# Reordering at the hand-over from routing to the experts: record writes in the rank step, start-up weight loads on the sync queue, and the weight split of block 1 on the scalar and vector engines

A Trainium2 kernel in raw Bass, reviewed for correctness before it was run.

## The reference

~~~python
import functools
import jax, jax.numpy as jnp
from jax import lax
import numpy as np
D_MODEL = 1024
BATCH = 1
SEQ = 2048
DEPTH = 1
DEC_BATCH = 8
DEC_SEQ = 4
PAST_LEN = 2048
PAGE_SIZE = 128
CHUNK = 128
A_GROUPS = 4
A_WIDTH = D_MODEL // 2
A_GROUP_DIM = A_WIDTH // A_GROUPS
HEAD_DIM = 64
B_HEADS = (D_MODEL // 2) // HEAD_DIM
B_KV_HEADS = 2
B_GROUP = B_HEADS // B_KV_HEADS
WINDOW = 128
ROPE_THETA = 10000.0
N_BRANCH = 2
N_GROUPS = 4
EXPERTS_PER_GROUP = 8
N_EXPERTS = N_GROUPS * EXPERTS_PER_GROUP
TOP_K = 2
EXPERT_HIDDEN = D_MODEL // 4
MOE_BLOCK = 128
EPS = 1e-6
Q_WIDTH = B_HEADS * HEAD_DIM
KV_WIDTH = B_KV_HEADS * HEAD_DIM
PROJ_SPLITS = [A_WIDTH, 2 * A_WIDTH, 2 * A_WIDTH + Q_WIDTH, 2 * A_WIDTH + Q_WIDTH + KV_WIDTH, 2 * A_WIDTH + Q_WIDTH + 2 * KV_WIDTH]
PROJ_COLS = 2 * A_WIDTH + Q_WIDTH + 2 * KV_WIDTH + N_BRANCH * D_MODEL
kernel_name = "gated_parallel_chunkmlp_swa_hmoe_step"
def rms_norm(x, g):
    x32 = x.astype(jnp.float32)
    y = x32 * lax.rsqrt(jnp.mean(x32 * x32, axis=-1, keepdims=True) + EPS)
    return (y * g.astype(jnp.float32)).astype(x.dtype)
def layer_norm(x, g, b):
    x32 = x.astype(jnp.float32)
    mu = jnp.mean(x32, axis=-1, keepdims=True)
    xc = x32 - mu
    y = xc * lax.rsqrt(jnp.mean(xc * xc, axis=-1, keepdims=True) + EPS)
    return (y * g.astype(jnp.float32) + b.astype(jnp.float32)).astype(x.dtype)
def adaln_params(c, w_ada, b_ada):
    m = jax.nn.silu(c) @ w_ada + b_ada
    return [p[:, None, :] for p in jnp.split(m, 6, axis=-1)]
def rope(x, positions):
    half = HEAD_DIM // 2
    inv = jnp.power(jnp.float32(ROPE_THETA), -2.0 * jnp.arange(half, dtype=jnp.float32) / HEAD_DIM)
    ang = positions.astype(jnp.float32)[:, None] * inv[None, :]
    cos = jnp.cos(ang)[:, None, :]
    sin = jnp.sin(ang)[:, None, :]
    x32 = x.astype(jnp.float32)
    x1, x2 = x32[..., :half], x32[..., half:]
    return jnp.concatenate([x1 * cos - x2 * sin, x2 * cos + x1 * sin], axis=-1).astype(x.dtype)
def sink_softmax(s, sink):
    m = jnp.maximum(jnp.max(s, axis=-1, keepdims=True), sink)
    e = jnp.exp(s - m)
    z = jnp.sum(e, axis=-1, keepdims=True) + jnp.exp(sink - m)
    return e / z
def chunk_spatial_gate(u, v_n, w_s, b_s):
    n, l, wd = v_n.shape
    nc = -(-l // CHUNK)
    lp = nc * CHUNK
    vp = jnp.pad(v_n, ((0, 0), (0, lp - l), (0, 0))).reshape(n, nc, CHUNK, A_GROUPS, A_GROUP_DIM)
    w = w_s * jnp.tril(jnp.ones((CHUNK, CHUNK), w_s.dtype))
    mixed = jnp.einsum('gij,ncjgd->ncigd', w, vp) + b_s.T[None, None, :, :, None]
    return u * mixed.reshape(n, lp, wd)[:, :l]
def swa_prompt(q, k, v, sinks):
    n, s_len, _, dh = q.shape
    nb = s_len // WINDOW
    qb = q.reshape(n, nb, WINDOW, B_KV_HEADS, B_GROUP, dh)
    kb = k.reshape(n, nb, WINDOW, B_KV_HEADS, dh)
    vb = v.reshape(n, nb, WINDOW, B_KV_HEADS, dh)
    prev = lambda t: jnp.concatenate([jnp.zeros_like(t[:, :1]), t[:, :-1]], axis=1)
    kk = jnp.concatenate([prev(kb), kb], axis=2)
    vv = jnp.concatenate([prev(vb), vb], axis=2)
    s = jnp.einsum('bnqhgd,bnkhd->bnhgqk', qb, kk).astype(jnp.float32) * (HEAD_DIM ** -0.5)
    qi = jnp.arange(WINDOW)[:, None]
    kj = jnp.arange(2 * WINDOW)[None, :]
    band = (kj >= qi) & (kj <= qi + WINDOW)
    not_first = jnp.arange(nb)[:, None, None] > 0
    valid = band[None] & (not_first | (kj >= WINDOW)[None])
    s = jnp.where(valid[None, :, None, None], s, -jnp.inf)
    sink = sinks.reshape(B_KV_HEADS, B_GROUP).astype(jnp.float32)[None, None, :, :, None, None]
    p = sink_softmax(s, sink)
    o = jnp.einsum('bnhgqk,bnkhd->bnqhgd', p.astype(vv.dtype), vv).reshape(n, s_len, B_HEADS * dh)
    cw = min(WINDOW, s_len)
    return o, k[:, s_len - cw:], v[:, s_len - cw:]
def swa_sample(q, k, v, cache_k, cache_v, sinks):
    n, t_len, _, dh = q.shape
    cw = cache_k.shape[1]
    kk = jnp.concatenate([cache_k.astype(k.dtype), k], axis=1)
    vv = jnp.concatenate([cache_v.astype(v.dtype), v], axis=1)
    qg = q.reshape(n, t_len, B_KV_HEADS, B_GROUP, dh)
    s = jnp.einsum('bqhgd,bkhd->bhgqk', qg, kk).astype(jnp.float32) * (HEAD_DIM ** -0.5)
    q_pos = PAST_LEN + jnp.arange(t_len)
    k_pos = jnp.concatenate([PAST_LEN - cw + jnp.arange(cw), PAST_LEN + jnp.arange(t_len)])
    diff = q_pos[:, None] - k_pos[None, :]
    valid = (diff >= 0) & (diff <= WINDOW)
    s = jnp.where(valid[None, None, None], s, -jnp.inf)
    sink = sinks.reshape(B_KV_HEADS, B_GROUP).astype(jnp.float32)[None, :, :, None, None]
    p = sink_softmax(s, sink)
    o = jnp.einsum('bhgqk,bkhd->bqhgd', p.astype(vv.dtype), vv).reshape(n, t_len, B_HEADS * dh)
    return o, k, v
def hier_route(h, w_rg, b_rg, w_re, b_re):
    lg = (h @ w_rg).astype(jnp.float32) + b_rg.astype(jnp.float32)
    pg = jax.nn.softmax(lg, axis=-1)
    g_sel = jnp.argmax(lg, axis=-1)
    p_top = jnp.take_along_axis(pg, g_sel[:, None], axis=-1)
    le = ((h @ w_re).astype(jnp.float32) + b_re.astype(jnp.float32)).reshape(-1, N_GROUPS, EXPERTS_PER_GROUP)
    le_g = jnp.take_along_axis(le, g_sel[:, None, None], axis=1)[:, 0]
    top_v, top_i = lax.top_k(le_g, TOP_K)
    wts = p_top * jax.nn.softmax(top_v, axis=-1)
    idx = (g_sel[:, None] * EXPERTS_PER_GROUP + top_i).astype(jnp.int32)
    return idx, wts
def routed_experts(h, idx, wts, w_gate, w_up, w_down):
    n, d = h.shape
    a = n * TOP_K
    flat_e = idx.reshape(-1)
    order = jnp.argsort(flat_e).astype(jnp.int32)
    sorted_e = flat_e[order]
    counts = jnp.zeros((N_EXPERTS,), jnp.int32).at[flat_e].add(1)
    padded = (counts + MOE_BLOCK - 1) // MOE_BLOCK * MOE_BLOCK
    pad_end = jnp.cumsum(padded)
    pad_start = pad_end - padded
    seg_start = jnp.cumsum(counts) - counts
    rank = jnp.arange(a, dtype=jnp.int32) - seg_start[sorted_e]
    dest = pad_start[sorted_e] + rank
    n_blocks = -(-a // MOE_BLOCK) + N_EXPERTS
    rows = n_blocks * MOE_BLOCK
    tok_sorted = order // TOP_K
    row_token = jnp.full((rows,), n, jnp.int32).at[dest].set(tok_sorted)
    block_expert = jnp.minimum(jnp.searchsorted(pad_end, jnp.arange(n_blocks, dtype=jnp.int32) * MOE_BLOCK, side='right'), N_EXPERTS - 1)
    h_pad = jnp.concatenate([h, jnp.zeros((1, d), h.dtype)], axis=0)
    xb = h_pad[row_token].reshape(n_blocks, MOE_BLOCK, d)
    def one_group(args):
        xg, e = args
        return (jax.nn.silu(xg @ w_gate[e]) * (xg @ w_up[e])) @ w_down[e]
    yb = lax.map(one_group, (xb, block_expert)).reshape(rows, d)
    y_sorted = yb[dest] * wts.reshape(-1)[order][:, None].astype(h.dtype)
    return jax.ops.segment_sum(y_sorted, tok_sorted, num_segments=n)
def layer_forward(x, c, positions, attn_fn, w_ada, b_ada, norm1_g, w_in, ln_v_g, ln_v_b, w_s, b_s, w_pa, w_pb, w_o, norm2_g, w_rg, b_rg, w_re, b_re, w_gate, w_up, w_down):
    n, l, d = x.shape
    shift1, scale1, gate1, shift2, scale2, gate2 = adaln_params(c, w_ada, b_ada)
    h = rms_norm(x, norm1_g) * (1 + scale1) + shift1
    u, v_a, q, k, v_b, gates = jnp.split(h @ w_in, PROJ_SPLITS, axis=-1)
    u = jax.nn.gelu(u)
    v_n = layer_norm(jax.nn.gelu(v_a), ln_v_g, ln_v_b)
    out_a = chunk_spatial_gate(u, v_n, w_s, b_s)
    q = rope(q.reshape(n, l, B_HEADS, HEAD_DIM), positions)
    k = rope(k.reshape(n, l, B_KV_HEADS, HEAD_DIM), positions)
    v_b = v_b.reshape(n, l, B_KV_HEADS, HEAD_DIM)
    out_b, k_rows, v_rows = attn_fn(q, k, v_b)
    g = jax.nn.sigmoid(gates.astype(jnp.float32)).astype(x.dtype)
    g_a, g_b = jnp.split(g, N_BRANCH, axis=-1)
    merged = g_a * (out_a @ w_pa) + g_b * (out_b @ w_pb)
    x = x + gate1 * (merged @ w_o)
    h2 = (rms_norm(x, norm2_g) * (1 + scale2) + shift2).reshape(n * l, d)
    idx, wts = hier_route(h2, w_rg, b_rg, w_re, b_re)
    y = routed_experts(h2, idx, wts, w_gate, w_up, w_down).reshape(n, l, d)
    x = x + gate2 * y
    return x, k_rows, v_rows, v_n
def setup_inputs(seed: int = 0) -> dict:
    key = jax.random.key(seed)
    ks = jax.random.split(key, 32)
    f32 = jnp.float32
    def nrm(k, shape, scale=1.0):
        return jax.random.normal(k, shape, f32) * scale
    L = DEPTH
    D = D_MODEL
    cw = min(WINDOW, PAST_LEN)
    return {
        'x_prompt': nrm(ks[0], (BATCH, SEQ, D)),
        'x_sample': nrm(ks[1], (DEC_BATCH, DEC_SEQ, D)),
        'cache_k': nrm(ks[2], (L, DEC_BATCH, cw, B_KV_HEADS, HEAD_DIM)),
        'cache_v': nrm(ks[3], (L, DEC_BATCH, cw, B_KV_HEADS, HEAD_DIM)),
        'c_prompt': nrm(ks[4], (BATCH, D)),
        'c_sample': nrm(ks[5], (DEC_BATCH, D)),
        'w_ada': nrm(ks[6], (L, D, 6 * D), 0.5 * D ** -0.5),
        'b_ada': nrm(ks[7], (L, 6 * D), 0.02),
        'norm1_g': 1.0 + nrm(ks[8], (L, D), 0.02),
        'w_in': nrm(ks[9], (L, D, PROJ_COLS), D ** -0.5),
        'ln_v_g': 1.0 + nrm(ks[10], (L, A_WIDTH), 0.02),
        'ln_v_b': nrm(ks[11], (L, A_WIDTH), 0.02),
        'w_s': nrm(ks[12], (L, A_GROUPS, CHUNK, CHUNK), CHUNK ** -0.5),
        'b_s': 1.0 + nrm(ks[13], (L, A_GROUPS, CHUNK), 0.02),
        'attn_sinks': nrm(ks[14], (L, B_HEADS), 0.5),
        'w_pa': nrm(ks[15], (L, A_WIDTH, D), A_WIDTH ** -0.5),
        'w_pb': nrm(ks[16], (L, Q_WIDTH, D), Q_WIDTH ** -0.5),
        'w_o': nrm(ks[17], (L, D, D), D ** -0.5),
        'norm2_g': 1.0 + nrm(ks[18], (L, D), 0.02),
        'w_rg': nrm(ks[19], (L, D, N_GROUPS), D ** -0.5),
        'b_rg': nrm(ks[20], (L, N_GROUPS), 0.01),
        'w_re': nrm(ks[21], (L, D, N_EXPERTS), D ** -0.5),
        'b_re': nrm(ks[22], (L, N_EXPERTS), 0.01),
        'w_gate': nrm(ks[23], (L, N_EXPERTS, D, EXPERT_HIDDEN), D ** -0.5),
        'w_up': nrm(ks[24], (L, N_EXPERTS, D, EXPERT_HIDDEN), D ** -0.5),
        'w_down': nrm(ks[25], (L, N_EXPERTS, EXPERT_HIDDEN, D), EXPERT_HIDDEN ** -0.5),
        'normf_g': 1.0 + nrm(ks[26], (D,), 0.02),
    }
def reference(x_prompt, x_sample, cache_k, cache_v, c_prompt, c_sample, w_ada, b_ada, norm1_g, w_in, ln_v_g, ln_v_b, w_s, b_s, attn_sinks, w_pa, w_pb, w_o, norm2_g, w_rg, b_rg, w_re, b_re, w_gate, w_up, w_down, normf_g):
    xp, xs = x_prompt, x_sample
    pos_p = jnp.arange(xp.shape[1])
    pos_s = PAST_LEN + jnp.arange(xs.shape[1])
    kp_list, vp_list, ks_list, vs_list, cv_list = [], [], [], [], []
    for l in range(DEPTH):
        lw = (w_ada[l], b_ada[l], norm1_g[l], w_in[l], ln_v_g[l], ln_v_b[l], w_s[l], b_s[l], w_pa[l], w_pb[l], w_o[l], norm2_g[l], w_rg[l], b_rg[l], w_re[l], b_re[l], w_gate[l], w_up[l], w_down[l])
        prompt_attn = functools.partial(swa_prompt, sinks=attn_sinks[l])
        sample_attn = functools.partial(swa_sample, cache_k=cache_k[l], cache_v=cache_v[l], sinks=attn_sinks[l])
        xp, kp, vp, _ = layer_forward(xp, c_prompt, pos_p, prompt_attn, *lw)
        xs, k_s, v_s, cv_s = layer_forward(xs, c_sample, pos_s, sample_attn, *lw)
        kp_list.append(kp)
        vp_list.append(vp)
        ks_list.append(k_s)
        vs_list.append(v_s)
        cv_list.append(cv_s)
    y_prompt = rms_norm(xp, normf_g)
    y_sample = rms_norm(xs, normf_g)
    k_prompt = jnp.stack(kp_list)
    v_prompt = jnp.stack(vp_list)
    k_sample = jnp.stack(ks_list)
    v_sample = jnp.stack(vs_list)
    chunk_v_sample = jnp.stack(cv_list)
    return (y_prompt, y_sample, k_prompt, v_prompt, k_sample, v_sample, chunk_v_sample)
_drawn_inputs = setup_inputs
def setup_inputs(seed=0):
    import zlib
    import numpy as np
    out = dict(_drawn_inputs(seed))
    spreads = {}
    factors = {'cache_k': 2.884,
     'norm1_g': 2.69,
     'ln_v_g': 2.686,
     'ln_v_b': 2.755,
     'b_s': 8.0,
     'attn_sinks': 63.882,
     'norm2_g': 5.338,
     'b_rg': 8.0,
     'b_re': 8.0,
     'normf_g': 7.669}
    for name, (base, spread) in spreads.items():
        noise = np.random.default_rng([zlib.crc32(name.encode()), seed]).standard_normal(out[name].shape)
        drawn = base * np.exp(spread * noise) if base else spread * noise
        out[name] = __import__('jax').numpy.asarray(drawn.astype(out[name].dtype))
    for name, factor in factors.items():
        out[name] = (out[name] * factor).astype(out[name].dtype)
    return out
~~~

## The kernel before

This version passed the check below.

Parts that the change does not touch are left out, as marked.

~~~python
from contextlib import ExitStack
import numpy as np
import concourse.bass as bass
from concourse import mybir
F32 = mybir.dt.float32
F32R = mybir.dt.float32r
I32 = mybir.dt.int32
U32 = mybir.dt.uint32
ALU = mybir.AluOpType
ACT = mybir.ActivationFunctionType
AX_X = mybir.AxisListType.X
P = 128
D = 1024
KD = D // P
SEQ = 2048
PAST = 2048
DEC_B, DEC_T = 8, 4
MS = DEC_B * DEC_T
NT = SEQ // P
TOKENS = SEQ + MS
AW = 512
GROUPS_A = 4
HD = 64
NH = 8
NKV = 2
NC = NH // NKV
WIN = 128
N_GROUPS, PER_GROUP = 4, 8
NE = N_GROUPS * PER_GROUP
EH = 256
HALF = HD // 2
EPS = 1e-6
MIX_COLS = 2 * AW + NH * HD + 2 * NKV * HD
GATE_A, GATE_B = MIX_COLS, MIX_COLS + D
MASKED = -1.0e30
REGION = (TOKENS + P - 1) // P * P
MAX_BLOCKS = (2 * TOKENS + NE * P) // P
TABLE = (NE + 1) * REGION + P
ROUTE_STEPS = 18
RING = 4
# ... lines 41 to 50 left out
def constants():
    inv = np.power(10000.0, -2.0 * np.arange(HALF) / HD).astype(np.float32)
    pos = np.concatenate([np.arange(SEQ), np.tile(PAST + np.arange(DEC_T), DEC_B)]).astype(np.float32)
# ... lines 54 to 75 left out
def program(nc, a, outs):
    stack = ExitStack()
    with stack:
        def dram(name, shape, dt=F32):
            return nc.dram_tensor(name, shape, dt).ap()
# ... lines 81 to 91 left out
        kept = {
            "counts": stack.enter_context(nc.sbuf_tensor("expert_counts", [P, NE], F32)),
            "ident": stack.enter_context(nc.sbuf_tensor("identity", [P, P], F32)),
            "c_t": stack.enter_context(nc.sbuf_tensor("silu_c_T", [P, KD, 1 + DEC_B], F32)),
# ... lines 96 to 105 left out
def tools(nc, ctx):
    def sb(name, shape, dt=F32):
        return ctx.enter_context(nc.sbuf_tensor(name, shape, dt))
# ... lines 109 to 113 left out
    def sem(name):
        used.append(nc.alloc_semaphore(name))
# ... lines 116 to 120 left out
def banks(nc, ctx, name):
    return [ctx.enter_context(nc.psum_tensor(f"{name}{n}", [P, 512], F32)) for n in range(8)]
# ... lines 123 to 127 left out
def sweep_mixers(nc, a, s, kept, outs):
    k_prompt, v_prompt, k_sample, v_sample, chunk_v = outs[2:]
    with ExitStack() as ctx:
# ... lines 131 to 134 left out
        with nc.sbuf_tensor("w_mix_raw", [P, KD, MIX_COLS], F32) as w_raw:
            pass
        w_lo = sb("w_mix_lo", [P, KD, MIX_COLS], F32R)
        with nc.sbuf_tensor("w_ada_slices", [P, KD - 1, 2 * D], F32) as w_ada:
# ... lines 139 to 205 left out
        S = NT
        R = 1 + DEC_B
# ... lines 208 to 218 left out
        HQ = NKV * NC * DEC_T
# ... lines 220 to 226 left out
        def _(sp):
# ... lines 228 to 234 left out
            for j in range(4):
                rows = slice(32 * j, 32 * j + R)
                sp.dma_start(ada[rows, :], a["b_ada"][0:1, j * 512:(j + 1) * 512].to_broadcast([R, 512])).then_inc(bias_in, 16)
                if j >= 2:
                    sp.dma_start(gains[rows, :], a["norm1_g"][0:1, (j - 2) * 512:(j - 1) * 512].to_broadcast([R, 512])).then_inc(bias_in, 16)
            for k in range(KD):
                sp.dma_start(w_raw[:, k, :], a["w_in"][0, k * P:(k + 1) * P, 0:MIX_COLS]).then_inc(raw_in[k], 16)
            sp.dma_start(rope[:, :], a["rope"][0:P, :]).then_inc(rope_in, 16)
            sp.dma_start(ws[:, :, :], a["w_s"][0].rearrange("g i j -> i g j")).then_inc(const_in, 16)
            sp.dma_start(ln[:, 0, :], a["ln_v_g"][0:1, :].to_broadcast([P, AW])).then_inc(const_in, 16)
            sp.dma_start(ln[:, 1, :], a["ln_v_b"][0:1, :].to_broadcast([P, AW])).then_inc(const_in, 16)
            sp.dma_start(mask[:, :, :], a["mask"].rearrange("p (n k) -> p n k", n=2)).then_inc(const_in, 16)
            sp.dma_start(sink[:, :], a["attn_sinks"][0:1, :].to_broadcast([P, NH])).then_inc(const_in, 16)
            with nc.allow_non_contiguous_dma(reason="a few small transposed vectors, once"):
                sp.dma_start(bs[:, :], a["b_s"][0].rearrange("g i -> i g")).then_inc(const_in, 16)
# ... lines 250 to 252 left out
            def sample_constants():
# ... lines 254 to 258 left out
                for n, part in enumerate((SCALE1, SHIFT1)):
                    sp.dma_start(mod_s[:, n, :], s["ada"][1:1 + DEC_B, part * D:(part + 1) * D].unsqueeze(1)
                                 .to_broadcast([DEC_B, DEC_T, D])).then_inc(sample_in, 16)
                sp.dma_start(mask_s[:, :], a["mask_s"]).then_inc(sample_in, 16)
                with nc.allow_non_contiguous_dma(reason="a few small transposed vectors, once"):
                    for g in range(GROUPS_A):
                        sp.dma_start(bs_s[:, g:g + 1], a["b_s"][0, g:g + 1, 0:DEC_T].unsqueeze(2)
                                     .to_broadcast([DEC_B, DEC_T, 1])).then_inc(sample_in, 16)
                    by_head = a["attn_sinks"].rearrange("o (h x) -> (o h) x", x=1)
                    for b in range(4):
                        for g in range(NKV):
                            at = b * HQ + g * NC * DEC_T
                            for j in range(2):
                                sp.dma_start(sink_s[at:at + NC * DEC_T, j:j + 1],
                                             by_head[g * NC:(g + 1) * NC, :].unsqueeze(1).to_broadcast([NC, DEC_T, 1])).then_inc(sample_in, 16)
            def stores(i, m):
                sp.wait_ge(lo_ready, i + 1)
# ... lines 276 to 507 left out
        def _(dve):
# ... lines 509 to 704 left out
            dve.wait_ge(smp_dve, 12)
            nc.vector.tensor_tensor(s_rows, s_rows, tiny[:, 48:50].unsqueeze(2).to_broadcast([P, 2, P + DEC_T]), ALU.mult).then_inc(smp_dve, 1)
            dve.wait_ge(smp_scored, 2)
            nc.vector.tensor_copy(pT_s, ps[4][:, 0:256]).then_inc(smp_dve, 1)
# ... lines 709 to 881 left out
def gate_a(nc, a, s, kept, sem, ps, weights, shared):
    with ExitStack() as ctx:
        sb = lambda name, shape, dt=F32: ctx.enter_context(nc.sbuf_tensor(name, shape, dt))
        w, raw, raw_in, raw_hi, raw_lo, raw_used, sample_T, quarter = weights
        Q = D // 4
        KW = KD + 8
# ... lines 888 to 891 left out
        R = 1 + DEC_B
        PARTS = (GATE1, SHIFT2, SCALE2, GATE2)
# ... lines 894 to 910 left out
        def on_sync(sp):
# ... lines 912 to 932 left out
            for j, part in enumerate(PARTS):
                sp.dma_start(sums[32 * j:32 * j + R, :], a["b_ada"][0:1, part * D:(part + 1) * D].to_broadcast([R, D])).then_inc(bias_in, 16)
            load_ada(1, 0, 1)
            load(3, 1)
# ... lines 937 to 942 left out
            scale2 = slice(32 * PARTS.index(SCALE2), 32 * PARTS.index(SCALE2) + R)
            sp.dma_start(gain[scale2, :], a["norm2_g"][0:1, :].to_broadcast([R, D])).then_inc(bias_in, 16)
            load(NT, 0)
            sp.wait_ge(ada_rows, 8)
# ... lines 947 to 1116 left out
def gate_b(nc, a, s, kept, sem, ps, weights, shared, small, ready, early):
    with ExitStack() as ctx:
        sb = lambda name, shape, dt=F32: ctx.enter_context(nc.sbuf_tensor(name, shape, dt))
        KW = 2 * KD
        w, raw, raw_in, raw_hi, raw_lo, raw_used, sample_T, quarter = weights
        Q = D // 4
# ... lines 1123 to 1139 left out
        FILL = 3 * TABLE // (2 * P)
# ... lines 1141 to 1178 left out
        def on_sync(sp):
# ... lines 1180 to 1223 left out
            for n, part in enumerate((GATE1, SCALE2, SHIFT2)):
                sp.dma_start(mods[:, n, :], s["ada"][0:1, part * D:(part + 1) * D].to_broadcast([P, D])).then_inc(const_in, 16)
            load_h(2)
            sp.wait_ge(shared["stored_ma"][0], 16 * (NT // 2 + 1))
            sp.wait_ge(shared["stored_pb"][0], 16 * (NT // 2 + 1))
            for n, part in enumerate((GATE1, SCALE2, SHIFT2)):
                for j in range(4):
                    cols = slice(part * D + j * Q, part * D + (j + 1) * Q)
                    sp.dma_start(mods_s[j * MS:(j + 1) * MS, n, :],
                                 s["ada"][1:1 + DEC_B, cols].unsqueeze(1).to_broadcast([DEC_B, DEC_T, Q])).then_inc(const_in, 16)
            load_m(2)
            stores(0, MS)
# ... lines 1236 to 1245 left out
        def on_gpsimd(pool):
# ... lines 1247 to 1254 left out
            pool.dma_start(wr[:, :, N_GROUPS:], a["w_re"][0].rearrange("(k p) c -> p k c", p=P)).then_inc(tables_in, 16)
            pool.dma_start(rb[:, 0:N_GROUPS], a["b_rg"][0:1, :].to_broadcast([P, N_GROUPS])).then_inc(tables_in, 16)
            pool.dma_start(rb[:, N_GROUPS:], a["b_re"][0:1, :].to_broadcast([P, NE])).then_inc(tables_in, 16)
            pool.dma_start(small[:, :], a["small"]).then_inc(tables_in, 16)
            pool.dma_start(before[:, :], a["before"]).then_inc(tables_in, 16)
            pool.wait_ge(setup, 5)
# ... lines 1261 to 1274 left out
            def scatter(i, m):
                wait_apart(pool, slot_ready, i + 1, passed)
                at, row = (slots_l, rec_l) if is_last(i) else (slots, rec)
                for k in range(2):
                    pool.indirect_dma_start(out=s["table"], out_offset=bass.IndirectOffsetOnAxis(ap=at[0:m, k:k + 1], axis=0),
                                            in_=row[0:m, k, :], in_offset=None).then_inc(scattered, 16)
            rms(0, MS)
            rms(1, P)
# ... lines 1283 to 1290 left out
        def on_scalar(act):
# ... lines 1292 to 1302 left out
            def split(i, m, first=False):
# ... lines 1304 to 1306 left out
                for n in range(2):
                    at = slice(n * 512, (n + 1) * 512)
                    last = nc.scalar.copy(mT[0][:, at], ps[2 + n][:, :]) if m == P else None
                (last or nc.scalar.copy(mT_s, ps[2][:, 0:Q])).then_inc(mT_hi, 1)
            def square(i, m):
                act.wait_ge(x1_ready, i + 1)
# ... lines 1313 to 1351 left out
        def on_vector(dve):
# ... lines 1353 to 1357 left out
            def constants_ready():
# ... lines 1359 to 1362 left out
                nc.vector.tensor_scalar(mods_s[:, 0, :], mods_s[:, 0, :], 0.5, None, ALU.mult).then_inc(gate1_halved, 1)
                nc.vector.tensor_scalar(idf[:, :], small[:, 40:41], float(NT * P), None, ALU.add).then_inc(gate1_halved, 1)
                nc.vector.tensor_reduce(quarters[:, 0:MS], kept["ident"][:, :].rearrange("p (j r) -> p r j", j=4), AX_X, ALU.add).then_inc(quartered, 1)
                dve.wait_ge(quartered, 1)
                nc.vector.tensor_copy(quarters[:, MS:].rearrange("p (j r) -> p j r", j=3),
                                      quarters[:, 0:MS].unsqueeze(1).to_broadcast([P, 3, MS])).then_inc(quartered, 1)
                dve.wait_ge(gate1_halved, 3)
            def gate(i, m, first=False):
# ... lines 1371 to 1404 left out
            def route(i, m, between=None):
# ... lines 1406 to 1417 left out
                nc.vector.tensor_scalar(r[0:m, 40:44], lg, gm, None, ALU.subtract).then_inc(g_diff, 1)
                step(nc.vector.scalar_tensor_tensor(out=pr, in0=lg, scalar=gm, in1=small[0:m, 32:36], op0=ALU.is_equal, op1=ALU.mult))
                step(nc.vector.tensor_reduce(pm, pr, AX_X, ALU.max))
                step(nc.vector.tensor_scalar(oh, pr, pm, None, ALU.is_equal))
                step(nc.vector.tensor_tensor(r[0:m, 64:96].rearrange("p (g e) -> p g e", g=N_GROUPS), le.rearrange("p (g e) -> p g e", g=N_GROUPS),
                                             oh.unsqueeze(2).to_broadcast([m, N_GROUPS, PER_GROUP]), ALU.mult))
                step(nc.vector.tensor_reduce(r[0:m, 96:104], r[0:m, 64:96].rearrange("p (g e) -> p e g", g=N_GROUPS), AX_X, ALU.add))
                if between is not None:
                    between()
                step(nc.vector.tensor_tensor(r[0:m, 60:64], oh, small[0:m, 36:40], ALU.mult))
                step(nc.vector.tensor_reduce(r[0:m, 38:39], r[0:m, 60:64], AX_X, ALU.add))
                step(nc.vector.max(r[0:m, 104:112], r[0:m, 96:104]))
                nc.vector.tensor_tensor(r[0:m, 49:50], r[0:m, 105:106], r[0:m, 104:105], ALU.subtract).then_inc(v_diff, 1)
                step(nc.vector.max_index(idx8[0:m, :], r[0:m, 104:112], r[0:m, 96:104]))
                step(nc.vector.tensor_copy(r[0:m, 112:114], idx8[0:m, 0:2]))
                step(nc.vector.scalar_tensor_tensor(out=r[0:m, 114:116], in0=r[0:m, 38:39].to_broadcast([m, 2]), scalar=float(PER_GROUP),
                                                    in1=r[0:m, 112:114], op0=ALU.mult, op1=ALU.add))
                e1, e2 = r[0:m, 114:115], r[0:m, 115:116]
                oh1, oh2, both = r[0:m, 128:160], r[0:m, 160:192], r[0:m, 192:224]
                step(nc.vector.tensor_scalar(oh1, small[0:m, 0:NE], e1, None, ALU.is_equal))
                step(nc.vector.tensor_scalar(oh2, small[0:m, 0:NE], e2, None, ALU.is_equal))
                nc.vector.tensor_tensor(both, oh1, oh2, ALU.add).then_inc(chosen, 1)
                dve.wait_ge(v_exp, i + 1)
                dve.wait_ge(g_exp, i + 1)
                step(nc.vector.scalar_tensor_tensor(out=r[0:m, 116:117], in0=r[0:m, 50:51], scalar=1.0, in1=r[0:m, 48:49], op0=ALU.add, op1=ALU.mult))
                step(nc.vector.reciprocal(r[0:m, 118:119], r[0:m, 116:117]))
                step(nc.vector.tensor_tensor(r[0:m, 119:120], r[0:m, 118:119], r[0:m, 50:51], ALU.mult))
                c.all()
            def rank(i, m):
                oh1, oh2 = r[0:m, 128:160], r[0:m, 160:192]
                c = Count(i, 9)
                def step(instruction):
                    instruction.then_inc(k_step, 1)
                    dve.wait_ge(k_step, c.next())
                dve.wait_ge(ranked, i + 1)
                step(nc.vector.tensor_tensor(r[0:m, 224:256], ps[2][0:m, 0:NE], kept["counts"][0:m, :], ALU.add))
                nc.vector.tensor_tensor(kept["counts"][:, :], kept["counts"][:, :], ps[2][:, 32:32 + NE], ALU.add).then_inc(counted, 1)
                step(nc.vector.tensor_tensor(oh1, oh1, r[0:m, 224:256], ALU.mult))
                step(nc.vector.tensor_tensor(oh2, oh2, r[0:m, 224:256], ALU.mult))
                step(nc.vector.tensor_reduce(r[0:m, 120:122], r[0:m, 128:192].rearrange("p (k e) -> p k e", k=2), AX_X, ALU.add))
                at, row = (slots_l, rec_l) if is_last(i) else (slots, rec)
                if not isinstance(i, int) or 0 < i < NT:
                    dve.wait_ge(scattered, i * 32)
                step(nc.vector.scalar_tensor_tensor(out=r[0:m, 122:124], in0=r[0:m, 114:116], scalar=float(REGION), in1=r[0:m, 120:122],
                                                    op0=ALU.mult, op1=ALU.add))
                step(nc.vector.tensor_copy(row[0:m, :, 0], idf[0:m, :].to_broadcast([m, 2])))
                step(nc.vector.scalar_tensor_tensor(out=row[0:m, :, 1], in0=idf[0:m, :].to_broadcast([m, 2]), scalar=2.0,
                                                    in1=small[0:m, 36:38], op0=ALU.mult, op1=ALU.add))
                step(nc.vector.tensor_copy(row[0:m, :, 2].bitcast(F32), r[0:m, 118:120]))
                step(nc.vector.tensor_copy(idf[:, :], small[:, 40:41]) if m == MS else nc.vector.tensor_scalar(idf[:, :], idf[:, :], float(P), None, ALU.add))
                nc.vector.tensor_copy(at[0:m, :], r[0:m, 122:124]).then_inc(slot_ready, 1)
                c.all()
            low(range(KD))
            gate(0, MS, True)
            gate(1, P)
            low(range(KD, KW))
            constants_ready()
            residual(0, MS, mods_s)
            def frame(i, m=P, m1=P, m2=P, before=P):
                if m1:
                    split(i + 1)
                    norm(i, m, mods if m == P else mods_s)
                else:
                    route(i - 1, before, lambda: norm(i, m, mods))
                if m1 and before:
                    route(i - 1, before)
                if m2:
                    gate(i + 2, m2)
                if m1 and not m2:
                    residual(i + 1, m1, mods)
                if before:
                    rank(i - 1, before)
                if m1 and m2:
                    residual(i + 1, m1, mods)
# ... lines 1492 to 1499 left out
        def on_tensor(pe):
# ... lines 1501 to 1539 left out
            def turn_m(i, m):
                pe.wait_ge(merged, i + 1)
                if not isinstance(i, int) or i > 2:
                    pe.wait_ge(counted, i - 2)
                turn(i, m, mb, 2, m_turned)
# ... lines 1545 to 1569 left out
            def rank(i, m):
                pe.wait_ge(chosen, i + 1)
                pe.wait_ge(mT_lo, min(i + 2, NT) if isinstance(i, int) else i + 2)
                nc.tensor.matmul(ps[2][0:m, 0:NE], before[0:m, 0:m], r[0:m, 192:224], start=True, stop=True)
                nc.tensor.matmul(ps[2][:, 32:32 + NE], ones[0:m, :], r[0:m, 192:224], start=True, stop=True).then_inc(ranked, 1)
# ... lines 1575 to 1606 left out
GU = KD * 2 * EH
DOWN = 2 * D
def load_gate_up(sp, a, ring, e, slot, done):
    ww = ring[:, slot * GU:(slot + 1) * GU].rearrange("p (k c) -> p k c", k=KD)
    one = lambda t: t[0, bass.ds(e, 1), :, :].rearrange("o (k p) h -> p (o k) h", p=P)
    sp.dma_start(ww[:, :, 0:EH], one(a["w_gate"])).then_inc(done, 16)
    sp.dma_start(ww[:, :, EH:], one(a["w_up"])).then_inc(done, 16)
def load_down(sp, a, ring, e, slot, done):
    ww = ring[:, slot * DOWN:(slot + 1) * DOWN].rearrange("p (k c) -> p k c", k=2)
    sp.dma_start(ww, a["w_down"][0, bass.ds(e, 1), :, :].rearrange("o (k p) d -> p (o k) d", p=P)).then_inc(done, 16)
# ... lines 1617 to 1627 left out
def gate_places(nc):
    with ExitStack() as ctx:
        split, raws = [], []
        for m in ("gate", "out"):
            with nc.sbuf_tensor(f"w_{m}_raw", [P, KD, D], F32) as w_raw:
                raws.append(w_raw)
            lo, hi = [ctx.enter_context(nc.sbuf_tensor(f"w_{m}_{n}", [P, KD, D], F32R)) for n in ("lo", "hi")]
            split.append((hi, lo))
        sample_T = ctx.enter_context(nc.sbuf_tensor("sample_T", [P, 2 * KD, MS], F32))
        h_parts = ctx.enter_context(nc.sbuf_tensor("h_parts", [P, 2, 2 * D], F32R))
        return raws, split, sample_T, h_parts
def gate_slices(a):
    for k in range(KD):
        yield a["w_in"][0, k * P:(k + 1) * P, GATE_A:GATE_A + D]
    for k in range(4):
        yield a["w_pa"][0, k * P:(k + 1) * P, :]
def list_blocks(nc, kept, sem, ps, small, ready):
    ni, n, zero, ends, ends_i, m, f, lists, rest = kept["lists"]
    step_done, listed, moved = sem("l_step"), sem("l_listed"), sem("l_moved")
    def on_vector(dve):
# ... lines 1648 to 1674 left out
        step(nc.vector.tensor_copy(lists[:, :], ps[7][0:1, 0:3 * P]))
        nc.vector.tensor_scalar(lists[:, 0:P], lists[:, 0:P], RING - 1, None, ALU.bitwise_and).then_inc(ready["lists"], 1)
    def on_tensor(pe):
        pe.wait_ge(listed, 1)
# ... lines 1679 to 1681 left out
    return lists, ends_i, rest, on_vector, on_tensor
def late_rows(ring, spare):
    slot = lambda n: ring[:, n * GU:(n + 1) * GU].rearrange("p (k d) -> p k d", d=D)
    gates = [slot(1)[:, k, :] for k in range(3)]
    rows = [slot(n)[:, k, :] for n in (0, 2, 3) for k in range(4)] + [spare[:, k, :] for k in range(NT + 1 - 12)]
    return (lambda at, m: rows[at][0:m, :]), gates
def experts(nc, a, s, kept, sb, sem, ps, ring, downs, listing, ready, outs):
    lists, ends, rest_cell = listing
    HG = GU // 2
# ... lines 1691 to 1699 left out
    idx = sb("row_tokens", [P, 4, 3], I32)
    rec = sb("row_records", [P, 5, 2], I32)
    w_in, d_in = ready["w_in"], ready["d_in"]
    w_ready, d_ready = sem("e_w_ready"), sem("e_down_ready")
    idx_in, x_in = [sem(f"e_idx_in{n}") for n in range(4)], (sem("e_x_in0"), sem("e_x_in1"))
# ... lines 1705 to 1711 left out
    NB, NX, NS = 4, 8, 12
    g_in, out_stored, late_in = [sem(f"c_pairs_in{k}") for k in range(NB)], sem("c_stored"), [sem(f"c_x1_in{k}") for k in range(2)]
    paired, weighted, summed = sem("c_paired"), sem("c_weighted"), sem("c_summed")
    sumsq, mean, root, done = sem("c_sumsq"), sem("c_mean"), sem("c_root"), sem("c_done")
    xc, (gate, gate_s, gf) = late_rows(ring, ready["spare_rows"])
    sq = ring[:, GU + 3 * D:GU + 4 * D]
    pair = [downs[:, n * DOWN:(n + 1) * DOWN].rearrange("p (k d) -> p k d", k=2) for n in range(3)] + [xg[:, :, :]]
    t, minus_half = ready["rms"], kept["half"]
    def pairs(sp, i, m):
# ... lines 1721 to 1725 left out
    PAIRS = MAX_BLOCKS // 2
    QUADS = MAX_BLOCKS // 4
    LAST = 4
    TOTAL, REST = 3, 4
    half = lambda slot: 1 if slot == LAST else slot % 2
    weight = lambda slot: rec[:, slot, 1:2].bitcast(F32)
    def listed(eng, field, b):
        if field == TOTAL:
            return eng.value_load(ends[0:1, NE - 1:NE], min_val=NE, max_val=MAX_BLOCKS)
        if field == REST:
            return eng.value_load(rest_cell[:, :], min_val=NE // 2 - 1, max_val=PAIRS - 1)
        at = field * P + b
        ap = lists[0:1, at:at + 1] if isinstance(at, int) else lists[0:1, bass.ds(at, 1)]
        return eng.value_load(ap, min_val=(0, 1, 0)[field], max_val=(RING - 1, NE, TABLE - P)[field])
    def on_sync(sp):
        def arrived(slot, times):
            sp.wait_ge(w_in[slot], times * 32)
            sp.sem_inc(w_ready, 1)
        def down_arrived(slot, times):
            sp.wait_ge(d_in[slot], times * 16)
            sp.sem_inc(d_ready, 1)
        def last_block(at):
            return sp.value_load(ends[0:1, at:at + 1] if isinstance(at, int) else ends[0:1, bass.ds(at, 1)], min_val=1, max_val=MAX_BLOCKS)
        sp.wait_ge(ready["o_done"], NT + 1)
        for e in range(2):
            load_down(sp, a, downs, e, e, d_in[e])
        for e in range(2, RING):
            load_gate_up(sp, a, ring, e, e, w_in[e])
            load_down(sp, a, downs, e, e, d_in[e])
        for e in range(2):
            arrived(e, 1)
            down_arrived(e, 1)
        assert RING == 4
        sp.wait_ge(ready["lists"], 1)
        def next_down(n, older):
            wait_apart(sp, down, last_block(n - RING - 2), passed)
            load_down(sp, a, downs, n - 2, older, d_in[older])
        def expert(g, slot, first=False):
            n, older = g * RING + slot, (slot - 2) % RING
            arrived(older, g + slot // 2)
            if not first or slot >= 2:
                down_arrived(slot, g)
            wait_apart(sp, w_lo, last_block(n - RING) * 2, passed)
            load_gate_up(sp, a, ring, n, slot, w_in[slot])
            if not first or slot >= 2:
                next_down(n, older)
        for par in range(2):
            wait_apart(sp, x_in[par], 16, passed)
        for slot in range(RING):
            expert(1, slot, first=True)
        with sp.Fori(2, NE // RING) as g:
            for slot in range(RING):
                expert(g, slot)
        for slot in range(2):
            arrived(slot + 2, NE // RING)
            down_arrived(slot, NE // RING)
            next_down(NE + slot, slot + 2)
        for slot in (2, 3):
            down_arrived(slot, NE // RING)
        x1, gates = late_rows(ring, ready["spare_rows"])
        for n, e in ((0, NE - 4), (1, NE - 2)):
            wait_apart(sp, w_lo, last_block(e) * 2, passed)
            for k in range(4):
                at = 4 * n + k
                sp.dma_start(x1(at, P), s["x1"][at * P:(at + 1) * P, :]).then_inc(x1_in, 16)
            if n == 0:
                wait_apart(sp, w_lo, last_block(NE - 3) * 2, passed)
                sp.dma_start(gates[0], s["ada"][0:1, GATE2 * D:].to_broadcast([P, D])).then_inc(gates_in, 16)
                sp.dma_start(gates[1][0:MS, :], s["ada"][1:1 + DEC_B, GATE2 * D:].unsqueeze(1)
                             .to_broadcast([DEC_B, DEC_T, D])).then_inc(gates_in, 16)
                sp.dma_start(gates[2], a["normf_g"].unsqueeze(0).to_broadcast([P, D])).then_inc(gates_in, 16)
        rest, total = listed(sp, REST, 0), listed(sp, TOTAL, 0)
        wait_apart(sp, w_lo, rest * 4 + 8, passed)
# ... lines 1799 to 1814 left out
    def on_gpsimd(pool):
# ... lines 1816 to 1825 left out
        def scatter(b, slot):
            wait_apart(pool, y_out, b + 1, passed)
            pool.indirect_dma_start(out=s["y2"], out_offset=bass.IndirectOffsetOnAxis(ap=rec[:, slot, 0:1].bitcast(U32), axis=0),
                                    in_=y[:, half(slot), :], in_offset=None,
                                    bounds_check=2 * TOKENS - 1, oob_is_err=False).then_inc(stored[half(slot)], 16)
# ... lines 1831 to 1859 left out
    def on_scalar(act):
        def tokens(b, slot):
            row = listed(act, 2, b)
            act.dma_start(idx[:, slot, :], s["table"][bass.ds(row, P), :]).then_inc(idx_in[slot], 16)
        def records(b, slot):
            row = listed(act, 2, b)
            act.dma_start(rec[:, slot, :], s["table"][bass.ds(row, P), 1:3]).then_inc(rec_in[slot], 16)
        def turned(b, slot):
            par = slot % 2
            act.wait_ge(x_turned, b + 1)
            if not isinstance(b, int) or b > 1:
                act.wait_ge(gu, b - 1)
            for n in range(2):
                last = nc.scalar.copy(xT[par][0][:, 4 * n:4 * n + 4, :], ps[n][:, :].rearrange("p (k m) -> p k m", m=P))
            last.then_inc(xT_hi, 1)
            tokens(b + 4, slot)
        def weights(b, par, parts=(0, 1)):
            slot = listed(act, 0, b)
            if 0 in parts:
                need = listed(act, 1, b)
                act.wait_ge(w_ready, need)
                if not isinstance(b, int) or b > 1:
                    act.wait_ge(gu, b - 1)
            for n in parts:
                nc.scalar.copy(wg[par][0][:, n * HG:(n + 1) * HG], ring[:, bass.ds(slot * GU + n * HG, HG)]).then_inc(w_hi, 1)
        def silu(b, par):
            act.wait_ge(gu, b + 1)
            nc.scalar.activation(th[:, :], ps[2 + par][:, 0:EH], ACT.Tanh, scale=0.5).then_inc(tanhed, 1)
        def hidden(b, par):
            act.wait_ge(h_turned, b + 1)
            if not isinstance(b, int) or b > 0:
                act.wait_ge(down, b)
            nc.scalar.activation(hT[0][:, :], ps[4][:, 0:P], ACT.Copy, scale=0.5)
            nc.scalar.activation(hT_rest[:, :], ps[4][:, P:2 * P], ACT.Copy, scale=0.5).then_inc(hT_ready, 1)
        def down_high(b):
            need, slot = listed(act, 1, b), listed(act, 0, b)
            act.wait_ge(d_ready, need)
            if not isinstance(b, int) or b > 0:
                act.wait_ge(down, b)
            nc.scalar.copy(wd[0][:, :], downs[:, bass.ds(slot * DOWN, D)]).then_inc(d_hi, 1)
        def weigh(b, slot, landed, before):
            act.wait_ge(down, b + 1)
            if before is not None:
                act.wait_ge(stored[half(slot)], before)
            act.wait_ge(rec_in[slot], landed)
            for n in range(2):
                last = nc.scalar.activation(y[:, half(slot), n * 512:(n + 1) * 512], ps[5 + n][:, :], ACT.Copy, scale=weight(slot))
            last.then_inc(y_out, 1)
        act.wait_ge(ready["o_done"], NT + 1)
        act.wait_ge(w_ready, 1)
        for n in range(2):
            nc.scalar.copy(wg[0][0][:, n * HG:(n + 1) * HG], ring[:, n * HG:(n + 1) * HG]).then_inc(w_hi, 1)
        act.wait_ge(ready["lists"], 1)
        act.wait_ge(ready["scattered"], 32 * (NT + 1))
        for n in range(4):
            tokens(n, n)
        for n in range(2):
            records(n, n)
        weights(1, 1)
        turned(0, 0)
        silu(0, 0)
        turned(1, 1)
        weights(2, 0)
        hidden(0, 0)
        down_high(0)
        total = listed(act, TOTAL, 0)
        def step(b, slot, landed, before):
            par = slot % 2
            silu(b, par)
            turned(b + 1, (slot + 1) % 4)
            weights(b + 2, par, (0,))
            weigh(b - 1, (slot - 1) % 4, landed, before)
            hidden(b, par)
            down_high(b)
            weights(b + 2, par, (1,))
            records(b + 1, (slot + 1) % 4)
        step(1, 1, 16, None)
        step(2, 2, 16, None)
        step(3, 3, 16, 16)
        with act.Fori(1, QUADS) as q:
            with act.If(q * 4 < total):
                step(q * 4, 0, q * 16, q * 32 - 16)
                step(q * 4 + 1, 1, q * 16 + 16, q * 32)
# ... lines 1943 to 1966 left out
    def on_vector(dve):
        def turned(b, par):
# ... lines 1969 to 1972 left out
            last.then_inc(xT_lo, 1)
        def weights(b, par, parts=(0, 1)):
            slot = listed(dve, 0, b)
            for n in parts:
                at = slice(n * HG, (n + 1) * HG)
                dve.wait_ge(w_hi, b * 2 + 1 + n)
                nc.vector.tensor_tensor(wg[par][1][:, at], ring[:, bass.ds(slot * GU + n * HG, HG)], wg[par][0][:, at].bitcast(F32),
                                        ALU.subtract).then_inc(w_lo, 1)
        def silu(b, par):
            dve.wait_ge(tanhed, b + 1)
            nc.vector.scalar_tensor_tensor(out=th[:, :], in0=th[:, :], scalar=1.0, in1=ps[2 + par][:, 0:EH],
                                           op0=ALU.add, op1=ALU.mult).then_inc(silued, 1)
            dve.wait_ge(silued, b + 1)
            nc.vector.tensor_tensor(h[:, :], ps[2 + par][:, EH:2 * EH], th[:, :], ALU.mult).then_inc(h_ready, 1)
        def down_low(b):
            slot = listed(dve, 0, b)
            dve.wait_ge(d_hi, b + 1)
            nc.vector.tensor_tensor(wd[1][:, :], downs[:, bass.ds(slot * DOWN, D)], wd[0][:, :].bitcast(F32), ALU.subtract).then_inc(d_lo, 1)
        def hidden_low(b):
            dve.wait_ge(hT_ready, b + 1)
            nc.vector.scalar_tensor_tensor(out=hT[1][:, :], in0=ps[4][:, 0:P], scalar=0.5, in1=hT[0][:, :].bitcast(F32),
                                           op0=ALU.mult, op1=ALU.subtract).then_inc(hT_lo, 1)
        def step(b, par):
            silu(b, par)
            turned(b + 1, 1 - par)
            weights(b + 1, 1 - par, (1,))
            weights(b + 2, par, (0,))
            hidden_low(b)
            down_low(b)
        for n in range(2):
            at = slice(n * HG, (n + 1) * HG)
            dve.wait_ge(w_hi, 1 + n)
            nc.vector.tensor_tensor(wg[0][1][:, at], ring[:, at], wg[0][0][:, at].bitcast(F32), ALU.subtract).then_inc(w_lo, 1)
        turned(0, 0)
        weights(1, 1)
        silu(0, 0)
        turned(1, 1)
        weights(2, 0, (0,))
        hidden_low(0)
        down_low(0)
        total = listed(dve, TOTAL, 0)
        step(1, 1)
        step(2, 0)
        step(3, 1)
        with dve.Fori(1, QUADS) as q:
            with dve.If(q * 4 < total):
                step(q * 4, 0)
                step(q * 4 + 1, 1)
                with dve.If(q * 4 + 2 < total):
                    step(q * 4 + 2, 0)
                    step(q * 4 + 3, 1)
        weights(listed(dve, REST, 0) * 2 + 3, 1, (1,))
        def add(i, m):
            k, rows = i % NB, gate if i < NT else gate_s
            dve.wait_ge(paired, i + 1)
            for h in range(2):
                at = slice(h * 512, (h + 1) * 512)
                last = nc.vector.tensor_tensor(pair[k][0:m, 0, at], ps[2 * k + h][0:m, :], rows[0:m, at], ALU.mult)
            last.then_inc(weighted, 1)
# ... lines 2032 to 2048 left out
    def on_tensor(pe):
        ident = kept["ident"]
        pe.wait_ge(ready["lists"], 1)
        def turn(b, par, n):
            pe.wait_ge(x_in[par], n * 16 + 16)
            if not isinstance(b, int) or b > 0:
                pe.wait_ge(xT_lo, b)
            for k in range(KD):
                last = nc.tensor.transpose(ps[k // 4][:, (k % 4) * P:(k % 4 + 1) * P], xg[:, par, k * P:(k + 1) * P], ident[:, :])
            last.then_inc(x_turned, 1)
        def gate_up(b, par):
            pe.wait_ge(w_lo, b * 2 + 1)
            pe.wait_ge(xT_lo, b + 1)
            if not isinstance(b, int) or b > 1:
                pe.wait_ge(h_ready, b - 1)
            for k in range(KD):
# ... lines 2065 to 2070 left out
        def turn_h(b, par):
            pe.wait_ge(h_ready, b + 1)
            if not isinstance(b, int) or b > 0:
                pe.wait_ge(hT_lo, b)
            for k in range(2):
                last = nc.tensor.transpose(ps[4][:, k * P:(k + 1) * P], h[:, k * P:(k + 1) * P], ident[:, :])
            last.then_inc(h_turned, 1)
        def out(b, par):
            slot = listed(pe, 0, b)
            pe.wait_ge(d_lo, b + 1)
            pe.wait_ge(hT_lo, b + 1)
            if not isinstance(b, int) or b > 0:
                pe.wait_ge(y_out, b)
            for n in range(2):
                at = slice(n * 512, (n + 1) * 512)
                three(nc.tensor, ps[5 + n][:, :], (hT[0][:, :], hT[1][:, :]), (wd[0][:, at], wd[1][:, at]), True, False)
                last = nc.tensor.matmul(ps[5 + n][:, :], hT_rest[:, :], downs[:, bass.ds(slot * DOWN + D + n * 512, 512)], start=False, stop=True)
            last.then_inc(down, 1)
        def step(b, par, n):
# ... lines 2090 to 2129 left out
def finish(nc, a, s, kept, outs):
    with ExitStack() as ctx:
# ... lines 2132 to 2143 left out
        with ExitStack() as gates:
            gates.enter_context(nc.sbuf_tensor("place_of_gates", [P, 4 * KD * D + 2 * KD * MS], F32))
# ... lines 2146 to 2154 left out
        with nc.sbuf_tensor("late_x1", [P, NT + 1 - 12, D], F32) as ready["spare_rows"]:
# ... lines 2156 to 2187 left out
_INS = ["x_prompt", "x_sample", "cache_k", "cache_v", "c_prompt", "c_sample", "w_ada", "b_ada", "norm1_g", "w_in", "ln_v_g",
        "ln_v_b", "w_s", "b_s", "attn_sinks", "w_pa", "w_pb", "w_o", "norm2_g", "w_rg", "b_rg", "w_re", "b_re", "w_gate", "w_up",
        "w_down", "normf_g"]
_OUTS = [(1, SEQ, D), (DEC_B, DEC_T, D), (1, 1, WIN, NKV, HD), (1, 1, WIN, NKV, HD), (1, DEC_B, DEC_T, NKV, HD),
         (1, DEC_B, DEC_T, NKV, HD), (1, DEC_B, DEC_T, AW)]
def kernel(**inputs):
# ... lines 2194 to 2199 left out
    for n, v in arrays.items():
        a[n.split("_", 1)[1]] = nc.dram_tensor(n, v.shape, mybir.dt.from_np(v.dtype), kind="ExternalInput").ap()
    outs = [nc.dram_tensor(f"out_{i}", shape, F32, kind="ExternalOutput").ap() for i, shape in enumerate(_OUTS)]
# ... lines 2203 to 2206 left out
~~~

## The change

The change shortens the gap between the last routing tile and the first expert matmul. In `rank`, the record fields that do not depend on the rank matmul are written before the wait on `ranked`, so they overlap with the tensor engine. The sync queue holds back the weights of experts 2 and 3 until the first two token gathers have landed, which keeps the DMA engines free for those gathers. The scalar and vector engines split the weights of block 1 into high and low parts while the scatter and the gathers are still under way.

~~~diff
--- before.py
+++ after.py
@@ -1448,24 +1448,24 @@
                 c = Count(i, 9)
                 def step(instruction):
                     instruction.then_inc(k_step, 1)
                     dve.wait_ge(k_step, c.next())
+                at, row = (slots_l, rec_l) if is_last(i) else (slots, rec)
+                if not isinstance(i, int) or 0 < i < NT:
+                    dve.wait_ge(scattered, i * 32)
+                step(nc.vector.tensor_copy(row[0:m, :, 0], idf[0:m, :].to_broadcast([m, 2])))
+                step(nc.vector.scalar_tensor_tensor(out=row[0:m, :, 1], in0=idf[0:m, :].to_broadcast([m, 2]), scalar=2.0,
+                                                    in1=small[0:m, 36:38], op0=ALU.mult, op1=ALU.add))
+                step(nc.vector.tensor_copy(row[0:m, :, 2].bitcast(F32), r[0:m, 118:120]))
+                step(nc.vector.tensor_copy(idf[:, :], small[:, 40:41]) if m == MS else nc.vector.tensor_scalar(idf[:, :], idf[:, :], float(P), None, ALU.add))
                 dve.wait_ge(ranked, i + 1)
                 step(nc.vector.tensor_tensor(r[0:m, 224:256], ps[2][0:m, 0:NE], kept["counts"][0:m, :], ALU.add))
                 nc.vector.tensor_tensor(kept["counts"][:, :], kept["counts"][:, :], ps[2][:, 32:32 + NE], ALU.add).then_inc(counted, 1)
                 step(nc.vector.tensor_tensor(oh1, oh1, r[0:m, 224:256], ALU.mult))
                 step(nc.vector.tensor_tensor(oh2, oh2, r[0:m, 224:256], ALU.mult))
                 step(nc.vector.tensor_reduce(r[0:m, 120:122], r[0:m, 128:192].rearrange("p (k e) -> p k e", k=2), AX_X, ALU.add))
-                at, row = (slots_l, rec_l) if is_last(i) else (slots, rec)
-                if not isinstance(i, int) or 0 < i < NT:
-                    dve.wait_ge(scattered, i * 32)
                 step(nc.vector.scalar_tensor_tensor(out=r[0:m, 122:124], in0=r[0:m, 114:116], scalar=float(REGION), in1=r[0:m, 120:122],
                                                     op0=ALU.mult, op1=ALU.add))
-                step(nc.vector.tensor_copy(row[0:m, :, 0], idf[0:m, :].to_broadcast([m, 2])))
-                step(nc.vector.scalar_tensor_tensor(out=row[0:m, :, 1], in0=idf[0:m, :].to_broadcast([m, 2]), scalar=2.0,
-                                                    in1=small[0:m, 36:38], op0=ALU.mult, op1=ALU.add))
-                step(nc.vector.tensor_copy(row[0:m, :, 2].bitcast(F32), r[0:m, 118:120]))
-                step(nc.vector.tensor_copy(idf[:, :], small[:, 40:41]) if m == MS else nc.vector.tensor_scalar(idf[:, :], idf[:, :], float(P), None, ALU.add))
                 nc.vector.tensor_copy(at[0:m, :], r[0:m, 122:124]).then_inc(slot_ready, 1)
                 c.all()
             low(range(KD))
             gate(0, MS, True)
@@ -1748,11 +1748,8 @@
             return sp.value_load(ends[0:1, at:at + 1] if isinstance(at, int) else ends[0:1, bass.ds(at, 1)], min_val=1, max_val=MAX_BLOCKS)
         sp.wait_ge(ready["o_done"], NT + 1)
         for e in range(2):
             load_down(sp, a, downs, e, e, d_in[e])
-        for e in range(2, RING):
-            load_gate_up(sp, a, ring, e, e, w_in[e])
-            load_down(sp, a, downs, e, e, d_in[e])
         for e in range(2):
             arrived(e, 1)
             down_arrived(e, 1)
         assert RING == 4
@@ -1770,8 +1767,11 @@
             if not first or slot >= 2:
                 next_down(n, older)
         for par in range(2):
             wait_apart(sp, x_in[par], 16, passed)
+        for e in range(2, RING):
+            load_gate_up(sp, a, ring, e, e, w_in[e])
+            load_down(sp, a, downs, e, e, d_in[e])
         for slot in range(RING):
             expert(1, slot, first=True)
         with sp.Fori(2, NE // RING) as g:
             for slot in range(RING):
@@ -1909,14 +1909,14 @@
         act.wait_ge(w_ready, 1)
         for n in range(2):
             nc.scalar.copy(wg[0][0][:, n * HG:(n + 1) * HG], ring[:, n * HG:(n + 1) * HG]).then_inc(w_hi, 1)
         act.wait_ge(ready["lists"], 1)
+        weights(1, 1)
         act.wait_ge(ready["scattered"], 32 * (NT + 1))
         for n in range(4):
             tokens(n, n)
         for n in range(2):
             records(n, n)
-        weights(1, 1)
         turned(0, 0)
         silu(0, 0)
         turned(1, 1)
         weights(2, 0)
@@ -2002,10 +2002,10 @@
         for n in range(2):
             at = slice(n * HG, (n + 1) * HG)
             dve.wait_ge(w_hi, 1 + n)
             nc.vector.tensor_tensor(wg[0][1][:, at], ring[:, at], wg[0][0][:, at].bitcast(F32), ALU.subtract).then_inc(w_lo, 1)
+        weights(1, 1)
         turned(0, 0)
-        weights(1, 1)
         silu(0, 0)
         turned(1, 1)
         weights(2, 0, (0,))
         hidden_low(0)
~~~

## The check

The check is the build for the chip, then a run in the instruction-level simulator with its race detector on. The run must end, and the outputs must be finite and agree with the reference within bounds. The ways it can end:

A. it passes
B. a data race: two accesses to the same memory (SBUF, PSUM or DRAM) that nothing orders, a PSUM bank conflict among them
C. a semaphore race: a wait that different increments can meet, or an increment or clear that is not ordered with a wait and can change what the wait sees
D. deadlock or hang: instructions wait on each other for ever, whether the build finds the cycle, the simulator stops, or the run times out
E. NaN or inf turns up in an output or on the way
F. wrong values: finite, but they differ from the reference by more than the check allows
G. a read of memory that was never written or still holds another tile's data, or an access out of bounds
H. the build refuses the kernel: no space, an operand or instruction that the hardware rules do not allow, or a check of the builder such as low-precision accumulation
I. the chip stops the program with an error

## The review, before the run

**`rank` in `gate_b`.** There are nine `step` calls before and after, so `Count(i, 9)` still holds.
- The moved writes read `idf`, `small` and `r[0:m, 118:120]`. The last is finished by waited steps in `route`.
- `row` is reused only after `dve.wait_ge(scattered, i * 32)`, which moves with the writes. For `i == NT` the separate `rec_l` and `slots_l` are used.
- `idf` is advanced after both of its readers, each one waited for.
- `counted` now follows the `scattered` wait. Scatter `i-1` itself waits only for `slot_ready` of the previous rank, and no cycle appears in the code shown.
- The reads of `ps[2]` still follow `ranked`.

**Sync queue.** The loads into slots 2 and 3 now follow the two `x_in` waits.
- `arrived(0, 1)` and `arrived(1, 1)` come earlier and raise `w_ready` to 2.
- `TOTAL` has a minimum of `NE`, which suggests at least one block per expert. Block 1 then belongs to expert 0 or 1, and its `need` is at most 2.
- The scalar engine can therefore finish `weights(1, 1)`, issue `tokens`, and let the gathers raise `x_in`.
- `expert(1, 0)` then waits for `w_in[2]`, whose load has been issued by that point. Block 2 may need `w_ready` 3 and gets it there. No deadlock found.

**Scalar engine.** `weights(1, 1)` follows `act.wait_ge(ready["lists"], 1)`, so its two `listed` reads are ordered. The table is still read only after `scattered`. Its `w_hi` increments 3 and 4 keep their place after 1 and 2.

**Vector engine.** This place deserves the least trust. `weights(1, 1)` now runs before `turned(0, 0)`, and its first line is `slot = listed(dve, 0, b)`. That is a `value_load` of `lists[0:1, 1:2]`.

Those bytes are written by the last instruction of `list_blocks`, also on the vector engine: `nc.vector.tensor_scalar(lists[:, 0:P], ..., ALU.bitwise_and).then_inc(ready["lists"], 1)`. The sync, scalar and tensor engines wait on `ready["lists"]`. No such wait by the vector engine appears in the code shown.

Between write and load, the only vector waits shown are `dve.wait_ge(w_hi, 1 + n)`, for values 1 and 2. The scalar engine raises both before its own wait on `lists`; they depend on `o_done` and `w_ready`. They say nothing about the write. The two `wg[0]` subtractions raise `w_lo`, which the vector engine does not wait for. The wait for `w_hi` 3 would carry the order through the scalar engine, but it stands after `slot` is loaded.

Before the change, `turned(0, 0)` came first. It depends on the scalar engine's `xT` copy, made after that engine's `lists` wait, so the load was ordered indirectly. The move removes that.

Program order on one engine does not cover this. The Trainium skill's VectorE page says that a same-engine read after write needs a semaphore. The kernel follows the same rule through `step`, `quartered` and `silued`. A register load by the sequencer can also run ahead of work queued on the datapath.

The stale value would probably be harmless. Before the mask the cell holds the expert number, 0 or 1, and `& 3` leaves it unchanged. The race detector judges order, not values, so it should still report the pair.

**Second doubt.** `wg[1]` was formerly written after `scattered` on the scalar engine, and on the vector engine after the first transposed copy. It is now written earlier. If its place overlaps a `gate_b` buffer that a scatter or store still reads, that is a race too. The allocation is not shown.

**Numerics and shapes.** No operand, dtype or arithmetic changes. PSUM use is unchanged.

Chances: A 13%, B 76%, C 3%, D 4%, E 0.5%, F 1.5%, G 1%, H 0.5%, I 0.5%.

Forecast: B

## The result

The version failed with a data race.

~~~text
RaceCondition: Single-core race (core 0)
READ(block_lists) without proper synchronization with prior op WRITE(block_lists) which is DVE instruction #1508, but this READ is only synchronized with DVE instructions through #1507.
Prior Instruction I-5234 : DVE TensorScalarPtr wait:S[l_step]>=19 out=[dt.int32@block_lists_set:[[384, 1], [1, 128]]] in=[dt.int32@block_lists_set:[[384, 1], [1, 128]], 3] op0=AluOpType.bitwise_and reverse0=False op1=AluOpType.bypass reverse1=False apply_transpose=False is_tensor_scalar_addr=False is_scalar_tensor_tensor=False is_tensor_tensor_scan=False negate_second_output=False  update:S[lists]++1
Current Instruction I-5240 : DVE TensorLoad out=[R[DVE_tmp_load_block_lists_5239]] in=[dt.int32@block_lists_set+1:[[384, 1], [1, 1]]] 
~~~

## The repair

A later version passed the same check. Against the failing version:

~~~diff
--- before.py
+++ after.py
@@ -1997,18 +1997,19 @@
             turned(b + 1, 1 - par)
             weights(b + 1, 1 - par, (1,))
             weights(b + 2, par, (0,))
             hidden_low(b)
             down_low(b)
         for n in range(2):
             at = slice(n * HG, (n + 1) * HG)
             dve.wait_ge(w_hi, 1 + n)
             nc.vector.tensor_tensor(wg[0][1][:, at], ring[:, at], wg[0][0][:, at].bitcast(F32), ALU.subtract).then_inc(w_lo, 1)
+        dve.wait_ge(ready["lists"], 1)
         weights(1, 1)
         turned(0, 0)
         silu(0, 0)
         turned(1, 1)
         weights(2, 0, (0,))
         hidden_low(0)
         down_low(0)
         total = listed(dve, TOTAL, 0)
         step(1, 1)
~~~

## Why

**The fault.** The change moves the vector engine's `weights(1, 1)` above `turned(0, 0)`. Its first line is `slot = listed(dve, 0, b)`. With field 0 and b = 1, `at = field * P + b` is 1, so this loads `lists[0:1, 1:2]` into a register. In the message that is I-5240, the `TensorLoad` from `block_lists_set+1`.

The write it collides with is the last vector instruction of `list_blocks`: `nc.vector.tensor_scalar(lists[:, 0:P], lists[:, 0:P], RING - 1, None, ALU.bitwise_and).then_inc(ready["lists"], 1)`. The message shows it as I-5234, DVE instruction #1508, with `op0=AluOpType.bitwise_and` and `update:S[lists]++1`. It covers elements 0 to 127, which include element 1.

**Why the read is covered only through #1507.** I-5234 carries `wait:S[l_step]>=19`. That wait proves that the vector work up to the instruction in front of it has completed. In code order that instruction is the `step(nc.vector.tensor_copy(lists[:, :], ...))`. The write's own completion is announced by `S[lists]`, and the vector engine does not wait for that semaphore before the load.

In the printed code between write and load, the vector engine waits for `w_hi` 1 and 2. The scalar engine raises both with the two copies that follow `act.wait_ge(w_ready, 1)`, and both stand before its own `act.wait_ge(ready["lists"], 1)`. They therefore carry nothing about the write. The two subtractions raise `w_lo`, which the vector engine does not await there. The wait for `w_hi` 3 inside `weights(1, 1)` would carry the order, since the scalar engine raises it after its `lists` wait, but it comes after the load.

**Why the earlier version passed.** There, `turned(0, 0)` stood first. Its waits are in lines left out. What it depends on is visible: the transposes follow `pe.wait_ge(ready["lists"], 1)`, and the scalar engine's `xT` copy follows that engine's own `lists` wait. Any wait of the vector engine on either of them passed the write's completion back to it. The order was borrowed from a neighbouring call, and the move gave it up.

**The repair.** It is one line, `dve.wait_ge(ready["lists"], 1)`, placed before `weights(1, 1)`. The semaphore is raised by the write itself on completion, so the wait creates the missing order. It is a cure and does not merely quiet the checker. It cannot deadlock, because the increment belongs to an instruction earlier in the vector engine's own stream.

**What the repair leaves alone.** The diff shows no other change, and the repaired version passed the same check. The record writes moved in `rank`, the later loads of slots 2 and 3 on the sync queue and the scalar engine's earlier `weights(1, 1)` therefore have nothing to do with this failure. The same run reported nothing against the earlier writing of `wg[1]`.

**Not settled.** No run shows which value the load would have returned, or whether the version without the wait would still have given correct outputs. Restoring the old order of `turned(0, 0)` and `weights(1, 1)` on the vector engine alone should also restore the borrowed order; not run.

## On a chip

Harm on a chip is possible but not shown: the Trainium skill's page "VectorE: DVE Perf Modes" measures stale reads between consecutive vector ops with no semaphore, and also says that one intervening vector op removes them, while here two subtractions stand between and the reader is a register load, a case it does not measure. The preceding `tensor_copy` is ordered, so a stale load would give the cell before the mask. If that cell holds the expert number of block 1, which the code suggests but left-out lines decide, the value is 0 or 1 and `& 3` does not change it.

## The review in hindsight

The review was right in both letter and place. The deciding step was to ask of each engine where it waits for `ready["lists"]`, and then to test the only waits the vector engine had left: "The scalar engine raises both before its own wait on `lists`". It also noticed that the wait for `w_hi` 3 comes too late, because `slot` is already loaded. The tool's message names exactly that write and that load.

One gap does not touch the forecast, for which the rule was rightly used. The review used the skill's rule on same-engine read after write without its other half, that an intervening vector op also removes the measured staleness. Two subtractions stand between here, so the rule supports the checker's objection better than it supports harm on a chip. The sentence on a register load running ahead of queued work was also stated without anything in the code that shows how `value_load` is executed.

The second doubt, the place of `wg[1]`, was fairly left open, since its allocation is not printed. The repaired version kept the earlier writes and passed.

## What to carry to other kernels

When a call is moved earlier on an engine, list every read and write in it, register loads such as `value_load` included, and find the wait that orders each one at the new place. A wait inside the call counts only for what follows it, and a wait for a semaphore that another engine raises does not order the read unless that raise is itself ordered, directly or through further waits, after the write's completion. An engine that reads back what it wrote needs such an order too, by a wait, such as one for the write's completion semaphore or one that carries it indirectly through another engine, or by an explicit drain; program order alone did not satisfy the race detector here.
